# A change to a kernel

A Trainium2 kernel in raw Bass. Each change is traced through the code before it is run; then its result is given, and at the end why.

## The inputs

From the reference program:

~~~python
D_MODEL = 1024
BATCH = 1
SEQ = 256
DEPTH = 2
N_MEM = 256
HEAD_DIM = 64
MIX_WIDTH = 3 * D_MODEL // 4
MIX_HEADS = MIX_WIDTH // HEAD_DIM
MEM_HEADS = 4
MEM_WIDTH = MEM_HEADS * HEAD_DIM
NSA_KV_GROUPS = 4
NSA_GROUP_SIZE = MIX_HEADS // NSA_KV_GROUPS
KV_WIDTH = NSA_KV_GROUPS * HEAD_DIM
CMP_BLOCK = 32
CMP_STRIDE = 16
CMP_HIDDEN = 2 * HEAD_DIM
SEL_BLOCK = 64
SEL_TOPN = 16
WINDOW = 512
NSA_Q_BLOCK = 64
FORCE_SCORE = 1.0e4
NSA_IN = MIX_WIDTH + 6 * KV_WIDTH + 3 * MIX_HEADS + MEM_WIDTH
DECAY_LORA = 64
ICLR_LORA = 64
GATE_LORA = 160
RW_SHIFT = 3 * MIX_WIDTH + DECAY_LORA + ICLR_LORA + GATE_LORA
RW_IN = RW_SHIFT + MEM_WIDTH
GN_EPS = 64e-5
FFN_HIDDEN = -(-8 * D_MODEL // (3 * 256)) * 256
N_NSA = (DEPTH + 1) // 2
N_RWKV = DEPTH // 2
RMS_EPS = 1e-6
NEG_INF = -1e30
DEPTH_2 = 1
CHUNK = 128
N_SGU_GROUPS = 8
SGU_WIDTH = D_MODEL
SGU_GROUP_DIM = SGU_WIDTH // N_SGU_GROUPS
N_HEADS = 8
HEAD_DIM_2 = 128
ATTN_WIDTH = N_HEADS * HEAD_DIM_2
Q_BLOCK = 128
def setup_inputs(seed=0):
    out = dict(first_inputs(seed))
    for name, value in second_inputs(seed + 1).items():
        if name != "x":
            out[name + "_2"] = value
    return out
def setup_inputs(seed=0):
    import zlib
    import numpy as np
    out = dict(_drawn_inputs(seed))
    spreads = {}
    factors = {'norm_mem': 7.099,
     'rw_w2': 50.981,
     'rw_k_k': 24.576,
     'rw_lnx_b': 14.573,
     'nsa_gate_b': 3.416,
     'rw_a2': 3.084,
     'rw_k_a': 6.412,
     'rw_lnx_w': 7.101}
    for name, (base, spread) in spreads.items():
        noise = np.random.default_rng([zlib.crc32(name.encode()), seed]).standard_normal(out[name].shape)
        drawn = base * np.exp(spread * noise) if base else spread * noise
        out[name] = __import__('jax').numpy.asarray(drawn.astype(out[name].dtype))
    for name, factor in factors.items():
        out[name] = (out[name] * factor).astype(out[name].dtype)
    return out
~~~

## The kernel

This version passes the check below. Parts that the changes do not touch are left out, as marked.

~~~python
import math
from contextlib import ExitStack
import numpy as np
import concourse.bass as bass
from concourse import mybir
F32 = mybir.dt.float32
F32R = mybir.dt.float32r
ALU = mybir.AluOpType
ACT = mybir.ActivationFunctionType
AX = mybir.AxisListType
P = 128
D = 1024
S = 256
QT = S // P
# ... lines 15 to 20 left out
FFN = 2816
FT = FFN // P
# ... lines 23 to 26 left out
EPS = 1e-6
# ... lines 28 to 32 left out
RING = 3
SPLITS = 2
PIECES = 2
SLOT = 2048
# ... lines 37 to 65 left out
    for qt in range(QT):
# ... lines 67 to 75 left out
    for qt in range(QT):
# ... lines 77 to 103 left out
def build(nc, T, out, ctx):
# ... lines 105 to 107 left out
    def sem(name):
        if name not in sems:
            sems[name] = ctx.enter_context(nc.semaphore(name))
        return sems[name]
    CAT, cst_np = shape_constants()
    base = (nc.sbuf_base + 63) // 64 * 64
# ... lines 114 to 122 left out
    ring = place("ring", RING * SLOT)
# ... lines 124 to 149 left out
    W_HI, W_LO = 0, SPLITS * SLOT
    w_hi = place("w_hi", SPLITS * SLOT, W_HI, F32R)
# ... lines 152 to 156 left out
    x_tm = x_res.rearrange("p (q c) -> p q c", q=QT)
    tm = rows_tm.rearrange("p (q c) -> p q c", q=QT)
# ... lines 159 to 222 left out
    ssq = tiny(2 * 10).rearrange("p (r q) -> p r q", q=QT)
    rms = tiny(2 * 10).rearrange("p (r q) -> p r q", q=QT)
# ... lines 225 to 229 left out
    half_sum = tiny(4).rearrange("p (q a) -> p q a", q=QT)
    mem_fm = tuple(tiles(place(f"mem_{part}", KT * S, MEM + m * KT * S, F32R)) for m, part in enumerate(("hi", "lo")))
# ... lines 232 to 239 left out
    def sc(pr, us):
        if isinstance(us, int):
            us = slice(us, us + 1)
        part, first = (sc_parts[pr][0], 0) if us.start < 8 else (sc_parts[pr][1], 8)
# ... lines 244 to 284 left out
    gains = take(4 * D).rearrange("p (g c) -> p g c", g=4)
    GAIN = {"final_norm": 0, "sgu_norm_g_2": 1, "mix_post_g_2": 2, "ffn_post_g_2": 3}
    u_g = take(QT * D).rearrange("p (q c) -> p q c", q=QT)
# ... lines 288 to 306 left out
    bank = [ctx.enter_context(nc.psum_tensor(f"bank{i}", [P, 512], F32)) for i in range(8)]
# ... lines 308 to 364 left out
    for qt in range(QT):
# ... lines 366 to 497 left out
    assert [name for name, _ in slots].index("wo1_3") % SPLITS == EARLY_SLOT
    SCALES = ["f0", "z", "f1", "b", "f2"]
    ROW_PRODUCTS = ["wo0_3", "f0_out10", "wo1_2", "f1_out10", "wo2_3", "f2_out10"]
    slot_no = {name: n for n, (name, _) in enumerate(slots)}
    landed, total = {}, [0] * RING
# ... lines 503 to 505 left out
        landed[name] = (n % RING, total[n % RING])
    split_names = [name for name, _ in slots]
    split_no = {name: m for m, name in enumerate(split_names)}
# ... lines 509 to 515 left out
    def pieces(name):
        w = width[name] // PIECES
        return [(i * w, (i + 1) * w) for i in range(PIECES)]
    unit_done = sem("unit_done")
    slot_landed = [sem(f"slot_landed{r}") for r in range(RING)]
    bank_free = [sem(f"bank_free{b}") for b in range(8)]
    def bank_of(name, i=0):
        return bank[uses[name][i][0]]
    def filled(name):
        return unit_done, number[name] + 1
    def evacuated(name, i=0):
        b, before = uses[name][i]
# ... lines 528 to 530 left out
    def tick(own, name=None):
        name = name or own["step"]
        own["counts"][name] = own["counts"].get(name, 0) + 1
        own["last"] = (sem(name), own["counts"][name])
        return sem(name)
    def freed(own, name, i=0):
        b, before = uses[name][i]
        own["last"] = (bank_free[b], before + 1)
        return bank_free[b]
    def last(own):
        return own["last"]
# ... lines 542 to 590 left out
    def _(sp):
        sp.dma_start(x_tm, T["x"][0].rearrange("(q p) c -> p q c", p=P)).then_inc(sem("x_in"), 16)
        sp.wait_ge(sem("vec_zero"), 1)
        for dst, src in vec_loads[1::2]:
            sp.dma_start(dst, src).then_inc(sem("vec_in"), 16)
        for n, (name, loads) in enumerate(slots):
            if n >= RING:
                sp.wait_ge(sem("lo_ready"), PIECES * (n - RING + 1))
            if name == "f0_in4":
                sp.wait_ge(*filled("f0_in0"))
# ... lines 601 to 604 left out
            if name == "f1_in4":
                sp.wait_ge(unit_done, number["f1_in0"] + 1)
                for gn, g in GAIN.items():
                    src = T[gn].rearrange("(a c) -> a c", a=1) if gn == "final_norm" else T[gn]
                    sp.dma_start(gains[:, g, :], src.to_broadcast((P, D))).then_inc(sem("gains_in"), 16)
                sp.dma_start(ws_raw, T["w_spatial_2"][0].rearrange("g t s -> t g s")).then_inc(sem("ws_in"), 16)
            r = n % RING
            for dst, src in loads(ring[:, r * SLOT:(r + 1) * SLOT]):
                sp.dma_start(dst, src).then_inc(slot_landed[r], 16)
# ... lines 614 to 616 left out
            if name == "ks":
                sp.wait_ge(sem("fm_full"), 4)
                sp.dma_start(tm, T["mem"][0].rearrange("(q p) c -> p q c", p=P)).then_inc(sem("mem_in"), 16)
        for i in range(4):
            sp.wait_ge(sem("post_added"), 5 + i)
            qt, half = divmod(i, 2)
            c = slice(half * 512, (half + 1) * 512)
            sp.dma_start(out[0].rearrange("(q p) c -> p q c", p=P)[:, qt, c], tm[:, qt, c]).then_inc(sem("y_out"), 16)
        sp.wait_ge(sem("y_out"), 64)
    @block.gpsimd
    def _(pool):
        own = counter("pool_step")
# ... lines 629 to 633 left out
        for pr in PR:
            pool.wait_ge(*evacuated(f"sc{pr}_2_1"))
            for li, s in enumerate(MERGES):
                for gi in range(3):
                    n = len(MERGES) * pr + li
                    if n >= 2:
                        pool.wait_ge(*filled(f"e{(n - 2) // len(MERGES)}_{MERGES[(n - 2) % len(MERGES)]}_{gi}"))
# ... lines 641 to 644 left out
    def _(pe):
# ... lines 646 to 652 left out
        def piece(name, i):
            pe.wait_ge(sem("lo_ready"), PIECES * split_no[name] + i + 1)
        def product(o, ahl, bhl, first, final):
            pe.matmul(o, ahl[0], bhl[0], start=first, stop=False)
            pe.matmul(o, ahl[0], bhl[1], start=False, stop=False)
            return pe.matmul(o, ahl[1], bhl[0], start=False, stop=final)
        def fm_unit(name, act, half=None):
# ... lines 660 to 675 left out
        def tm_unit(name, act, half=None):
# ... lines 677 to 700 left out
        def row_unit(tag, j, n, act, rows_made=None, first=0):
            name = f"{tag}{j}"
            final = n - 1 if first == 0 else first - 1
            if rows_made is not None:
                pe.wait_ge(sem("hidden_lo"), rows_made)
            begin(name)
            w = split(name, 2)
            tile_ready(2 * j)
            def tile_product(a, qt):
                k = 2 * j + a
                for half in range(2):
                    ins = product(bank_of(f"{tag}{first}", 2 * qt + half)[:, :], [v[:, k, qt * P:(qt + 1) * P] for v in act],
                                  [v[:, a, half * 512:(half + 1) * 512] for v in w], k == 2 * first, k == 2 * final + 1)
                return ins
            if j != final:
                for a in range(2):
                    piece(name, a)
                    for qt in range(QT):
                        ins = tile_product(a, qt)
            else:
                piece(name, 1)
                for qt in range(QT):
                    for a in range(2):
                        ins = tile_product(a, qt)
                    if qt == 0:
                        ins.then_inc(sem("tile0_done"), 1)
            ins.then_inc(unit_done, 1)
# ... lines 728 to 749 stand in the diff
            fm_event[0] += 1
            for j in range(4):
                pe.wait_ge(sem(ready), value + j * step)
                for a in range(2):
                    for qt in range(QT):
                        k = 2 * j + a
                        src = tm[:, qt, k * P:(k + 1) * P]
                        ins = pe.transpose(bank[4 + j][:, a * S + qt * P:a * S + (qt + 1) * P], src, ident)
                ins.then_inc(sem("fm_full"), 1)
        def residual_to_fm(base, ready):
            fm_event[0] += 1
            for qt in range(QT):
                for half in range(2):
                    pe.wait_ge(*ready(2 * qt + half))
                    for k in range(4 * half, 4 * half + 4):
                        ins = pe.transpose(bank[base + k // 2][:, (k % 2) * S + qt * P:(k % 2) * S + (qt + 1) * P],
                                           x_tm[:, qt, k * P:(k + 1) * P], ident)
# ... lines 767 to 769 left out
        def spread_scale(tag):
            name = f"scale_{tag}"
            begin(name)
            pe.wait_ge(sem("diagonal_ready"), SCALES.index(tag) + 1)
# ... lines 774 to 779 left out
        def tile_ready(k):
            if expected[0] is not None and k % 2 == 0:
                pe.wait_ge(sem("fm_lo"), expected[0] + k // 2 + 1)
                if k == KT - 2:
                    expected[0] = None
# ... lines 785 to 820 left out
        def attention(which, between=None):
# ... lines 822 to 1315 left out
        residual_to_fm(4, lambda i: (sem("post_added"), i + 1))
        ffn("f2")
    @block.scalar
    def _(act):
        own = counter("act_step")
        tiles2 = lambda a: a.rearrange("p i t -> p (i t)")
        copy = ACT.Identity
# ... lines 1323 to 1325 left out
        for dst, src in vec_loads[0::2]:
            act.dma_start(dst, src).then_inc(sem("vec_in"), 16)
        def squares(r, src):
            if last(own):
                act.wait_ge(*last(own))
            act.activation(sbuf_p, src[:, 0, :], ACT.Square, accum_out=ssq[:, r, 0:1]).then_inc(tick(own, "sq_act"), 1)
        roots = [0]
        def root(r):
            roots[0] += 1
            act.wait_ge(sem("ms_ready"), roots[0])
            act.activation(rms[:, r, :], ssq[:, r, :], ACT.Sqrt).then_inc(tick(own, "rt_ready"), 1)
# ... lines 1337 to 1348 left out
        for dst, src in smalls:
# ... lines 1350 to 1353 left out
        def from_banks(outs, base=4):
            e = fm_event[0]
            fm_event[0] += 1
            for j in range(4):
                act.wait_ge(sem("fm_full"), 4 * e + j + 1)
                for k in (2 * j, 2 * j + 1):
                    for dst, gain in outs:
                        b = bank[base + j][:, (k % 2) * S:(k % 2 + 1) * S]
                        if gain is None:
                            ins = act.activation(dst[0][:, k, :], b, copy)
                        else:
                            ins = act.activation(dst[0][:, k, :], b, copy, scale=V(*gain(k)))
                ins.then_inc(tick(own, "fm_hi"), 1)
        split_at = [0]
        def ahead(name):
            split_to(split_end(name))
        def split_to(end):
            while split_at[0] < end:
                m = split_at[0]
                split_at[0] += 1
                new = split_names[m]
                r, v = landed[new]
                act.wait_ge(slot_landed[r], v)
                if m >= SPLITS:
                    act.wait_ge(*filled(split_names[m - SPLITS]))
                if new in MEM_UNITS:
                    w = w_hi[:, (m % SPLITS) * SLOT:(m % SPLITS + 1) * SLOT].rearrange("p (k n) -> p k n", k=KT)
                    raw = ring[:, r * SLOT:(r + 1) * SLOT].rearrange("p (k n) -> p k n", k=KT)
                    for k in range(KT):
                        ins = act.activation(w[:, k, :], raw[:, k, :], copy, scale=V("norm_mem", 8 * int(new[-1]) + k))
                        if k % (KT // PIECES) == KT // PIECES - 1:
                            ins.then_inc(tick(own, "hi_ready"), 1)
                    continue
# ... lines 1387 to 1392 stand in the diff
        def two(name):
            return bank_of(name)[:, :].rearrange("p (q c) -> p q c", q=2)
        def exps(n):
            kind, i = heads[n]
            act.wait_ge(sem("nmax_ready"), n + 1)
            if n >= 2:
                act.wait_ge(sem("pt_full"), n - 1)
            for qt, c, nk in head_parts(n)[4]:
                src = score_bank(n) if kind == "mem1" else sbuf_s[:, (n % 2) * 512:]
# ... lines 1402 to 1405 left out
        def copy_pt(n):
# ... lines 1407 to 1410 left out
            act.activation(sbuf_pt[:, (n % 2) * 512:(n % 2) * 512 + w], pt_bank[:, 0:w], copy).then_inc(tick(own, "pt_copied"), 1)
        def attention(which, between=None, to_end=False):
            st = STAGES[which]
            for n in range(st[0], st[-1] + (3 if to_end else 2)):
                if n in st:
                    exps(n)
                if to_end:
                    between(n - st[0])
                if n - 1 in st:
                    copy_pt(n - 1)
                if between and not to_end and n in st:
                    between(n - st[0])
        def high_hidden(tag, j):
            act.wait_ge(sem("hidden_ready"), hid_base[tag] + j + 1)
            act.activation(hT[0][:, j, :], hidden[:, j % 2, :], copy).then_inc(tick(own, "hidden_hi"), 1)
        def linear(names, outs):
            for name in names:
                ahead(name)
                if name in outs:
                    evac(name, *outs[name])
# ... lines 1431 to 1450 stand in the diff
        def ffn(tag, base):
            for j in range(FT):
                ahead(f"{tag}_in{j}")
                act.wait_ge(*evacuated(f"{tag}_in{j}"))
                if j >= 2:
                    act.wait_ge(sem("hidden_ready"), hid_base[tag] + j - 1)
                act.activation(silu[:, j % 2, :], scaled[:, j % 2, 0:S], ACT.Silu).then_inc(tick(own, "silu_ready"), 1)
                if j:
                    high_hidden(tag, j - 1)
            high_hidden(tag, FT - 1)
            for j in range(FT // 2 - 1):
# ... lines 1462 to 1475 left out
        def pair_copy(s):
# ... lines 1477 to 1479 left out
            for p in range(2):
                act.wait_ge(sem("pair_pt"), 2 * s + p + 1)
                act.activation(sbuf_pt[:, p * 512:p * 512 + w], bank[6 + p][:, 0:w], copy).then_inc(tick(own, "pair_copied"), 1)
        def queries(j):
            act.wait_ge(*filled(f"q{j}"))
# ... lines 1485 to 1488 left out
            ins.then_inc(freed(own, f"q{j}"), 1)
        def hidden_rows(v):
            act.wait_ge(*filled(f"hid{v}"))
            act.activation(hid[:, v, :], bank_of(f"hid{v}")[:, 0:4 * NCMP],
                           ACT.Gelu_apprx_tanh).then_inc(freed(own, f"hid{v}"), 1)
# ... lines 1494 to 1588 left out
        for j in range(3):
            for n, dst, b0 in (("w2", sg, "rw_w0"), ("a2", iclr, "rw_a0")):
                act.wait_ge(*filled(f"{n}_{j}"))
                act.activation(dst[:, 2 * j, :], bank_of(f"{n}_{j}")[:, 0:S], ACT.Sigmoid, bias=V(b0, 2 * j))
                act.activation(dst[:, 2 * j + 1, :], bank_of(f"{n}_{j}")[:, S:2 * S], ACT.Sigmoid,
                                        bias=V(b0, 2 * j + 1)).then_inc(freed(own, f"{n}_{j}"), 1)
# ... lines 1595 to 1613 left out
        def scale_gate(i):
            act.wait_ge(sem("bonus_ready"), i + 1)
            act.activation(g_fm[:, i, :], g_fm[:, i, :], copy, scale=V("rw_lnx_w", i)).then_inc(tick(own, "gate_scaled"), 1)
        for pr in PR:
            for w in range(3):
                if pr == 0 and w == 2:
                    act.wait_ge(*filled("z8"))
                    for r in PR:
                        act.activation(tt[r], C("chunk_ident").unsqueeze(1).to_broadcast((P, H, CH)), copy).then_inc(tick(own, "ident_set"), 1)
                    act.wait_ge(*filled("crT"))
                    act.activation(fm_of["wo1"][0][:, 6:8, :], two("crT"), copy).then_inc(tick(own, "cross_hi"), 1)
# ... lines 1625 to 1656 left out
        for j in range(3):
            act.wait_ge(sem("mix1_ready"), j + 1)
            act.activation(fm_of["wo1"][0][:, 2 * j:2 * j + 2, :], mix_fm[:, 2 * j:2 * j + 2, :], copy).then_inc(tick(own, "mix1_hi"), 1)
# ... lines 1660 to 1675 left out
        def rows_out(name, dst, func):
            act.wait_ge(*filled(name))
            for qt in range(QT):
                ins = act.activation(dst[:, qt, :], two(name)[:, qt, :], func, scale=row_total[:, qt:qt + 1])
            ins.then_inc(freed(own, name), 1)
        part = lambda dst, j: dst[:, :, j * 256:(j + 1) * 256]
        for j in range(4):
            ahead(f"sv{j}")
            if j == 0:
                act.wait_ge(sem("diagonal_ready"), SCALES.index("b") + 1)
# ... lines 1686 to 1700 left out
        def block2_rows(name):
            dst = {"su": u_g, "ga": sga, "gb": sgb}[name[:2]]
# ... lines 1703 to 1706 left out
            n = st[0] + m
            if n in st:
                exps(n)
            if n - 1 in st:
                copy_pt(n - 1)
            block2_rows(name)
        block2_rows("gb2")
        rows_out("gb3", part(sgb, 3), ACT.Sigmoid)
# ... lines 1715 to 1721 stand in the diff
        ahead("wo2_3")
        root(8)
        ffn("f2", 2 * FT)
        root_table()
        post_squares(1, "f2_out0", f"f2_out{FT // 2 - 1}")
    @block.vector
    def _(dve):
        own = counter("dve_step")
        flat = lambda a: a.rearrange("p i t -> p (i t)")
        norms, inverses, scales, posts = [0], [0], [0], [0]
        def mean_square(r, src):
            dve.tensor_tensor_reduce(out=sbuf_s[:, :], in0=src[:, 1, :], in1=src[:, 1, :], scale=1.0, scalar=0.0,
                                              op0=ALU.mult, op1=ALU.add, accum_out=ssq[:, r, 1:2]).then_inc(tick(own), 1)
# ... lines 1735 to 1737 left out
            dve.tensor_scalar(ssq[:, r, :], ssq[:, r, :], 1.0 / D, EPS, ALU.mult, ALU.add).then_inc(tick(own, "ms_ready"), 1)
        def inverse(r):
            inverses[0] += 1
            dve.wait_ge(sem("rt_ready"), inverses[0])
            dve.reciprocal(rms[:, r, :], rms[:, r, :]).then_inc(tick(own), 1)
# ... lines 1743 to 1746 left out
        def scale_rows(r, src, dst):
            inverse(r)
            for qt in range(QT):
                ins = dve.tensor_scalar(dst[:, qt, :], src[:, qt, :], rms[:, r, qt:qt + 1], None, ALU.mult)
            ins.then_inc(tick(own, "tm_ready"), 1)
        def scale_diagonal(scale):
            if scales[0]:
                dve.wait_ge(*filled(f"scale_{SCALES[scales[0] - 1]}"))
            scales[0] += 1
            for qt in range(QT):
                ins = dve.tensor_scalar(diagonal[:, qt, :], ident, scale[:, qt:qt + 1], None, ALU.mult)
            ins.then_inc(tick(own, "diagonal_ready"), 1)
        def scale_rows_ready(tag):
            evac(f"scale_{tag}", row_scale, bank_of(f"scale_{tag}")[:, 0:S])
# ... lines 1761 to 1784 stand in the diff
            fm_event[0] += 1
            for j in range(4):
                dve.wait_ge(sem("fm_hi"), 4 * e + j + 1)
                for k in (2 * j, 2 * j + 1):
                    for dst, gain in outs:
                        b = bank[base + j][:, (k % 2) * S:(k % 2 + 1) * S]
                        hi = dst[0][:, k, :].bitcast(F32)
                        if gain is None:
                            ins = dve.tensor_tensor(dst[1][:, k, :], b, hi, ALU.subtract)
                        else:
                            ins = dve.scalar_tensor_tensor(out=dst[1][:, k, :], in0=b, scalar=V(*gain(k)), in1=hi,
                                                           op0=ALU.mult, op1=ALU.subtract)
                ins.then_inc(tick(own, "fm_lo"), 1)
        split_at = [0]
        def ahead(name):
            split_to(split_end(name))
        def low_piece(m, i):
            r, _ = landed[split_names[m]]
            lo, hi = pieces(split_names[m])[i]
            dve.wait_ge(sem("hi_ready"), PIECES * m + i + 1)
            c = slice((m % SPLITS) * SLOT + lo, (m % SPLITS) * SLOT + hi)
            dve.tensor_tensor(w_lo[:, c], ring[:, r * SLOT + lo:r * SLOT + hi], w_hi[:, c].bitcast(F32),
                              ALU.subtract).then_inc(tick(own, "lo_ready"), 1)
        def split_to(end):
            while split_at[0] < end:
                m = split_at[0]
                split_at[0] += 1
                new = split_names[m]
                r, _ = landed[new]
                if new in MEM_UNITS:
                    wh, wl = [w[:, (m % SPLITS) * SLOT:(m % SPLITS + 1) * SLOT].rearrange("p (k n) -> p k n", k=KT) for w in (w_hi, w_lo)]
                    raw = ring[:, r * SLOT:(r + 1) * SLOT].rearrange("p (k n) -> p k n", k=KT)
                    for k in range(KT):
                        if k % (KT // PIECES) == 0:
                            dve.wait_ge(sem("hi_ready"), PIECES * m + k // (KT // PIECES) + 1)
# ... lines 1820 to 1834 left out
        def evac(name, dst, src=None):
            dve.wait_ge(*filled(name))
            dve.tensor_copy(dst, bank_of(name)[:, :] if src is None else src).then_inc(freed(own, name), 1)
        def two(name):
            return bank_of(name)[:, :].rearrange("p (q c) -> p q c", q=2)
        def product_tile(final, i):
            if i == 0:
                dve.wait_ge(sem("tile0_done"), ROW_PRODUCTS.index(final) + 1)
            if i == 2:
                dve.wait_ge(*filled(final))
        def residual(tag, final):
            for i in range(4):
                product_tile(final, i)
                o = x_tm[:, i // 2, (i % 2) * 512:(i % 2 + 1) * 512]
                dve.tensor_tensor(o, bank_of(tag, i)[:, :], o, ALU.add).then_inc(freed(own, tag, i), 1)
            dve.wait_ge(*last(own))
        def maxima(n):
# ... lines 1852 to 1860 left out
            for qt, c, nk in head_parts(n)[4]:
                o = (n % 2) * 512 + c
                dve.tensor_tensor_reduce(
                    out=sbuf_s[:, o:o + nk], in0=score_bank(n)[:, c:c + nk], in1=C("causal")[:, c:c + nk], scale=1.0,
                    scalar=-3e38, op0=ALU.add, op1=ALU.max, accum_out=nmax[:, n, qt:qt + 1]).then_inc(tick(own), 1)
            dve.wait_ge(*last(own))
            dve.tensor_scalar(nmax[:, n, :], nmax[:, n, :], -1.0, None, ALU.mult).then_inc(tick(own, "nmax_ready"), 1)
        def finish(n):
            kind, i = heads[n]
            dve.wait_ge(sem("o_full"), n + 1)
            dve.reciprocal(coef[:, n, :], rsum[:, n, :]).then_inc(tick(own), 1)
# ... lines 1872 to 1878 left out
        def attention(which, between=None, to_end=False, after=None):
# ... lines 1880 to 1891 left out
        def low_hidden(j, base):
            dve.wait_ge(sem("hidden_hi"), base + j + 1)
            dve.tensor_tensor(hT[1][:, j, :], hidden[:, j % 2, :], hT[0][:, j, :].bitcast(F32),
                              ALU.subtract).then_inc(tick(own, "hidden_lo"), 1)
        def ffn(tag, base):
            for j in range(FT):
                if j == 0:
                    scale_rows_ready(tag)
                dve.wait_ge(*filled(f"{tag}_in{j}"))
                dve.tensor_tensor(scaled[:, j % 2, :].rearrange("p (b t) -> p b t", b=2), two(f"{tag}_in{j}"), scaled_pair(),
                                  ALU.mult).then_inc(freed(own, f"{tag}_in{j}"), 1)
                ahead(f"{tag}_in{j}")
                dve.wait_ge(sem("silu_ready"), base + j + 1)
# ... lines 1905 to 1920 left out
        def lay_blocks(v):
            for gp in range(2):
                dve.wait_ge(*filled(f"dup{v}"))
# ... lines 1924 to 1932 left out
                ins.then_inc(freed(own, f"dup{v}", gp), 1)
        def pair_maxima(s):
# ... lines 1935 to 1944 left out
            for p in range(2):
                for qt, c, nk in pair_segments(s):
                    o = p * 512 + c
                    dve.tensor_tensor_reduce(
                        out=sbuf_s[:, o:o + nk], in0=bank[4 + p][:, c:c + nk], in1=C("dist")[:, c:c + nk], scale=1.0,
                        scalar=-3e38, op0=ALU.add, op1=ALU.max, accum_out=pair_max[:, s, p, qt:qt + 1]).then_inc(tick(own), 1)
# ... lines 1951 to 1954 left out
        def pair_finish(s):
            kind, i = PAIRS[s]
            dve.wait_ge(sem("pair_o"), s + 1)
            dve.reciprocal(pair_coef[:, s], pair_sum[:, s]).then_inc(tick(own), 1)
# ... lines 1959 to 1980 left out
        def compressed_softmax():
            dve.wait_ge(sem("pad_zero"), 1)
            for p in range(2):
                dve.wait_ge(*filled(f"cs{p}"))
# ... lines 1985 to 1991 left out
                ins.then_inc(freed(own, f"cs{p}"), 1)
# ... lines 1993 to 2000 left out
        def compressed_probabilities():
            dve.wait_ge(sem("ecmp_ready"), 1)
            dve.tensor_reduce(c_cmp, sv[:, :, 0:NCMP], AX.X, ALU.add).then_inc(tick(own), 1)
# ... lines 2004 to 2009 left out
            dve.reciprocal(c_cmp, c_cmp).then_inc(tick(own), 1)
# ... lines 2011 to 2014 left out
        def compressed_finish():
            part = zshift[:, 0:2 * 384].rearrange("p (b h r d) -> p b h r d", b=2, h=2, r=R)
            for j in range(4):
                qt, gp = divmod(j, 2)
                dve.wait_ge(*filled(f"oc{j}"))
                dve.tensor_tensor(part[:, j % 2],
                                  bank_of(f"oc{j}")[:, 0:384].rearrange("p (h r d) -> p h r d", h=2, r=R),
                                  cc4[:, :, qt, gp].unsqueeze(3).to_broadcast((P, 2, R, DH)),
                                  ALU.mult).then_inc(freed(own, f"oc{j}"), 1)
                dve.wait_ge(*last(own))
                dst = tm[:, qt, gp * 384:(gp + 1) * 384]
                dve.tensor_tensor(dst, dst, part[:, j % 2].rearrange("p h r d -> p (h r d)"), ALU.add).then_inc(tick(own), 1)
        def step_end(s):
            if s == 0:
                evac("kc", flat(kcvT[:, 0]))
                dve.wait_ge(*filled("glT"))
                dve.wait_ge(sem("small_in"), 16 * SMALL_DMAS)
                dve.tensor_tensor(gates, two("glT")[:, :, 0:3 * H], gate_b.unsqueeze(1).to_broadcast((P, QT, 3 * H)),
                                  ALU.add).then_inc(freed(own, "glT"), 1)
# ... lines 2034 to 2129 left out
        def prepare(step):
# ... lines 2131 to 2139 left out
            if step == 2:
                for j in range(3):
                    dve.wait_ge(*filled(f"kb_{j}"))
                    part = flat(kk[:, 2 * j:2 * j + 2, :])
                    dve.scalar_tensor_tensor(out=part, in0=part, scalar=-1.0, in1=bank_of(f"kb_{j}")[:, :],
                                             op0=ALU.mult, op1=ALU.mult).then_inc(freed(own, f"kb_{j}"), 1)
# ... lines 2146 to 2161 left out
        for part, (o, n) in ((mu_rest, VEC["rw_mu"]), (rate_rest, VEC["rw_k_a"])):
            dve.tensor_scalar(part, vec[:, o:o + n], -1.0, 1.0, ALU.mult, ALU.add).then_inc(tick(own, "rest_ready"), 1)
        mix("z9")
        mix("z10")
        dve.wait_ge(*filled("qm1"))
        dve.scalar_tensor_tensor(out=qmem[:, :].rearrange("p (b t) -> p b t", b=2), in0=two("qm1"), scalar=DH ** -0.5, in1=scaled_pair(),
                                 op0=ALU.mult, op1=ALU.mult).then_inc(freed(own, "qm1"), 1)
# ... lines 2169 to 2183 left out
        def dve_hop(hop, c):
            rq = slice((c % 2) * CH, (c % 2 + 1) * CH)
            if hop == "z":
                dve.wait_ge(*filled(f"z{c}c"))
                for p in range(2):
                    y = y0[c // 2][rq, p * 384:(p + 1) * 384]
                    dve.wait_ge(*evacuated(f"y0{c // 2}_{p}"))
                    dve.tensor_tensor(y, bank_of(f"z{c}c", p)[rq, 0:384], y, ALU.add).then_inc(freed(own, f"z{c}c", p), 1)
            if hop == "late" and c < 3:
                dve.wait_ge(*filled(f"h{c}c"))
# ... lines 2194 to 2196 left out
                if c:
                    dve.tensor_tensor(new, h, state[:, c % 2], ALU.add).then_inc(freed(own, f"h{c}c"), 1)
                    dve.wait_ge(*last(own))
                    dve.tensor_tensor(new, new, decay, ALU.mult).then_inc(tick(own, "state_ready"), 1)
                else:
                    dve.tensor_tensor(new, h, decay, ALU.mult).then_inc(freed(own, f"h{c}c"), 1)
# ... lines 2203 to 2209 left out
        def add_bonus(i):
# ... lines 2211 to 2213 left out
            dve.scalar_tensor_tensor(out=bonus[:, i, :], in0=bonus[:, i, :], scalar=V("rw_lnx_b", i), in1=g_fm[:, i, :],
                                     op0=ALU.add, op1=ALU.mult).then_inc(tick(own, "bonus_ready"), 1)
# ... lines 2216 to 2219 left out
        for pr in PR:
            for j, p in SCORE_BLOCKS:
                dve.wait_ge(*filled(f"sc{pr}_{j}_{p}"))
                u = p * NT + 2 * j
                dve.tensor_tensor(sc(pr, slice(u, u + 2)).rearrange("p u (c b) t -> p (u c) (b t)", c=2),
                                  bank_of(f"sc{pr}_{j}_{p}")[:, :].rearrange("p (c t) -> p c t", c=4),
                                  wmask, ALU.mult).then_inc(freed(own, f"sc{pr}_{j}_{p}"), 1)
# ... lines 2227 to 2231 left out
            if pr:
                dve.wait_ge(sem("cross_hi"), 1)
                dve.tensor_tensor(fm_of["wo1"][1][:, 6:8, :], two("crT"), fm_of["wo1"][0][:, 6:8, :].bitcast(F32),
                                  ALU.subtract).then_inc(freed(own, "crT"), 1)
        for pr in PR:
            for s in MERGES:
                if pr and ("e", s) in CHAIN_SLOTS:
                    dve_hop(*CHAIN_SLOTS["e", s])
                for gi in range(3):
                    name = f"t{pr}_{s}_{gi}"
                    dve.wait_ge(*filled(name))
                    us = slice(4 * gi, 4 * gi + 4)
                    dve.tensor_tensor(tt[pr][:, us, :], bank_of(name)[:, 0:4 * CH].rearrange("p (u t) -> p u t", u=4),
                                      tt[pr][:, us, :], ALU.add).then_inc(freed(own, name), 1)
# ... lines 2246 to 2265 left out
        for j in range(3):
            dve.wait_ge(*filled(f"gm_{j}"))
            t = slice(2 * j, 2 * j + 2)
            dve.scalar_tensor_tensor(out=flat(y_fm[:, t, :]), in0=bank_of(f"gm_{j}")[:, :],
                                              scalar=-1.0 / DH, in1=flat(y_fm[:, t, :]), op0=ALU.mult, op1=ALU.add).then_inc(freed(own, f"gm_{j}"), 1)
        split_to(split_no["wo1_0"] + 1)
        dve.wait_ge(*filled("gv"))
        dve.tensor_scalar(narrow[0:H, :], bank_of("gv")[0:H, 0:S], 1.0 / DH, GN_EPS,
                          ALU.mult, ALU.add).then_inc(freed(own, "gv"), 1)
# ... lines 2275 to 2287 left out
        dve.reciprocal(narrow[0:H, :], narrow[0:H, :]).then_inc(tick(own, "rstd_ready"), 1)
        weigh(1), weigh(2)
        dve.wait_ge(*last(own))
        for j in range(3):
            dve.wait_ge(*filled(f"gr_{j}"))
            ts = slice(2 * j, 2 * j + 2)
            dve.tensor_tensor(flat(y_fm[:, ts, :]), bank_of(f"gr_{j}")[:, :], flat(y_fm[:, ts, :]), ALU.mult).then_inc(freed(own, f"gr_{j}"), 1)
            dve.wait_ge(*last(own))
            dve.tensor_tensor(mix_fm[:, ts, :], y_fm[:, ts, :], bonus[:, ts, :], ALU.add).then_inc(tick(own, "mix1_ready"), 1)
# ... lines 2297 to 2309 left out
        dve.wait_ge(sem("gains_in"), 16 * len(GAIN))
# ... lines 2311 to 2313 left out
        for qt in range(QT):
# ... lines 2315 to 2320 left out
        dve.tensor_tensor(row_total, rms[:, 5, :], rms[:, 6, :], ALU.mult).then_inc(tick(own), 1)
# ... lines 2322 to 2328 left out
        for j in range(2):
            dve.wait_ge(*filled(f"wsT{j}"))
            dve.tensor_tensor(wsT[:, 4 * j:4 * j + 4, :],
                                       bank_of(f"wsT{j}")[:, :].rearrange("p (g t) -> p g t", g=4),
                                       C("tri").unsqueeze(1).to_broadcast((P, 4, P)), ALU.mult).then_inc(freed(own, f"wsT{j}"), 1)
        bnv = bn.rearrange("p (q a s) -> p q a s", q=2, a=2)
        mvv = mv[:, 0:4].rearrange("p (q s) -> p q s", q=2)
        def spatial_norm(part):
# ... lines 2337 to 2340 left out
            if part == 1:
# ... lines 2342 to 2344 left out
                dve.tensor_scalar(mv[:, 4:6], mvv[:, :, 1], EPS, None, ALU.add).then_inc(tick(own, "lnvar_ready"), 1)
            if part == 2:
                dve.wait_ge(sem("lnstd_ready"), 1)
                dve.reciprocal(mv[:, 4:6], mv[:, 4:6]).then_inc(tick(own), 1)
# ... lines 2349 to 2357 left out
        dve.wait_ge(*filled("sf"))
        dve.tensor_tensor(narrow[0:NFH], bank_of("sf")[0:NFH, 0:S], row_scale[0:NFH], ALU.mult).then_inc(freed(own, "sf"), 1)
        def queries(j):
            ahead(f"fq{j}")
            dve.wait_ge(*filled(f"fq{j}"))
            dve.scalar_tensor_tensor(out=q2[:, 2 * j:2 * j + 2, :], in0=two(f"fq{j}"), scalar=P ** -0.5, in1=scaled_pair(),
                                     op0=ALU.mult, op1=ALU.mult).then_inc(freed(own, f"fq{j}"), 1)
        queries(0)
        dve.wait_ge(*filled("sfT"))
        dve.tensor_tensor(tmpf[:, 0], two("sfT")[:, :, 0:NFH],
                                   b_forget.unsqueeze(1).to_broadcast((P, QT, NFH)), ALU.add).then_inc(freed(own, "sfT"), 1)
# ... lines 2369 to 2379 left out
        for j in range(4):
            ahead(f"fk{j}")
            dve.wait_ge(*filled(f"fk{j}"))
            dve.tensor_tensor(k2[:, 2 * j:2 * j + 2, :], two(f"fk{j}"), scaled_pair(), ALU.mult).then_inc(freed(own, f"fk{j}"), 1)
            spatial_norm(j)
            if j == 1:
                dve.wait_ge(*filled("cc"))
                dve.tensor_scalar(ccum[0:NFH, :], bank_of("cc")[0:NFH, 0:S], -1.0, None, ALU.mult).then_inc(freed(own, "cc"), 1)
        for j in range(4):
            ahead(f"fv{j}")
            dve.wait_ge(*filled(f"fv{j}"))
            for qt in range(QT):
                ins = dve.tensor_scalar(v_a[:, qt, j * 256:(j + 1) * 256], two(f"fv{j}")[:, qt, :], row_total[:, qt:qt + 1], None, ALU.mult)
            ins.then_inc(freed(own, f"fv{j}"), 1)
        def spatial_gate(js):
            for j in js:
                dve.wait_ge(*filled(f"sgu{j}"))
                qt, half = divmod(j, 2)
                dve.wait_ge(*evacuated(f"su{2 * half}")), dve.wait_ge(*evacuated(f"su{2 * half + 1}"))
                for a in range(4):
                    g = 4 * half + a
                    u = u_g[:, qt, g * P:(g + 1) * P]
                    ins = dve.scalar_tensor_tensor(out=u, in0=bank_of(f"sgu{j}")[:, a * P:(a + 1) * P],
                                                   scalar=vecs2[:, g:g + 1], in1=u, op0=ALU.add, op1=ALU.mult)
                ins.then_inc(freed(own, f"sgu{j}"), 1)
        def part(a, j):
            return a[:, :, j * 256:(j + 1) * 256]
        def gate_spatial(j):
            dve.wait_ge(*evacuated(f"ga{j}"))
            dve.wait_ge(*last(own))
            dve.tensor_tensor(part(u_g, j), part(u_g, j), part(sga, j), ALU.mult).then_inc(tick(own), 1)
        def combine(j):
            dve.wait_ge(*evacuated(f"gb{j}"))
            dve.wait_ge(*last(own))
            dve.tensor_tensor(part(tm, j), part(tm, j), part(sgb, j), ALU.mult).then_inc(tick(own), 1)
            dve.wait_ge(*last(own))
            dve.tensor_tensor(part(tm, j), part(tm, j), part(u_g, j), ALU.add).then_inc(tick(own, "tm_ready"), 1)
# ... lines 2417 to 2421 left out
            ahead(name)
            if m in (4, 5):
                spatial_gate((2 * m - 8, 2 * m - 7))
            if n - 2 in st:
                finish(n - 2)
            if m >= 5 and m < 9:
                gate_spatial(m - 5)
        combine(0), combine(1)
        ahead("gb2")
# ... lines 2431 to 2444 stand in the diff
    "rw_k_k", "rw_k_a", "rw_r_k", "rw_lnx_w", "rw_lnx_b", "final_norm", "mix_pre_g_2", "w_in_2", "b_forget_2",
    "sgu_norm_g_2", "w_spatial_2", "b_spatial_2", "w_out_2", "mix_post_g_2", "ffn_pre_g_2", "w_gate_2", "w_up_2",
    "w_down_2", "ffn_post_g_2"]
def kernel(**inputs):
    import numpy as _np
    import concourse.bacc as _bacc
    from concourse import mybir as _mybir
    from concourse.bass_utils import run_bass_kernel_spmd as _run
    nc = _bacc.Bacc("TRN2", target_bir_lowering=False, num_devices=1)
# ... lines 2454 to 2461 left out
    out = nc.dram_tensor("out_0", (1, S, D), F32, kind="ExternalOutput").ap()
# ... lines 2463 to 2465 left out
~~~

## The check

Each version is built for the chip and then run in the instruction-level simulator with its race detector on. The run must end, and the outputs must be finite and agree with the reference within bounds. A version can fail by a data race, a semaphore race, a deadlock, NaN or inf, wrong values, a read of memory that it has not written, or a refusal by the build. The simulator fills memory that was never written with NaN and refuses most reads of bytes that still belong to an earlier tile.

## Change 1, to the kernel above

~~~diff
--- before.py
+++ after.py
@@ -728,22 +728,27 @@
         def last_rows(tag, n, act, rows_made=None):
             pair = (n - 2, n - 1)
             w = {j: split(f"{tag}{j}", 2) for j in pair}
-            for qt in range(QT):
+            def last_product(j, a, qt, half):
+                k = 2 * j + a
+                return product(bank_of(f"{tag}0", 2 * qt + half)[:, :], [v[:, k, qt * P:(qt + 1) * P] for v in act],
+                               [v[:, a, half * 512:(half + 1) * 512] for v in w[j]], k == 0, k == 2 * n - 1)
+            for j in pair:
+                if rows_made is not None:
+                    pe.wait_ge(sem("hidden_lo"), rows_made + 2 * j + 2)
+                tile_ready(2 * j)
+                piece(f"{tag}{j}", 1)
+                for a in range(2):
+                    for half in range(2):
+                        ins = last_product(j, a, 0, half)
+            ins.then_inc(sem("tile0_done"), 1)
+            for half in range(2):
                 for j in pair:
-                    if qt == 0:
-                        if rows_made is not None:
-                            pe.wait_ge(sem("hidden_lo"), rows_made + 2 * j + 2)
-                        tile_ready(2 * j)
-                        piece(f"{tag}{j}", 1)
                     for a in range(2):
-                        k = 2 * j + a
-                        for half in range(2):
-                            ins = product(bank_of(f"{tag}0", 2 * qt + half)[:, :], [v[:, k, qt * P:(qt + 1) * P] for v in act],
-                                          [v[:, a, half * 512:(half + 1) * 512] for v in w[j]], k == 0, k == 2 * n - 1)
-                    if qt:
+                        ins = last_product(j, a, 1, half)
+                    if half:
                         ins.then_inc(unit_done, 1)
-                if qt == 0:
-                    ins.then_inc(sem("tile0_done"), 1)
+                if half == 0:
+                    ins.then_inc(sem("half_done"), 1)
         fm_event = [0]
         def to_fm(ready, value, step=0):
             e = fm_event[0]
@@ -1387,6 +1392,15 @@
                 for lo, hi in pieces(new):
                     act.activation(w_hi[:, (m % SPLITS) * SLOT + lo:(m % SPLITS) * SLOT + hi],
                                    ring[:, r * SLOT + lo:r * SLOT + hi], copy).then_inc(tick(own, "hi_ready"), 1)
+        def high_pieces(m, which):
+            assert m == split_at[0]
+            r, v = landed[split_names[m]]
+            act.wait_ge(slot_landed[r], v)
+            act.wait_ge(*filled(split_names[m - SPLITS]))
+            for i in which:
+                lo, hi = pieces(split_names[m])[i]
+                act.activation(w_hi[:, (m % SPLITS) * SLOT + lo:(m % SPLITS) * SLOT + hi],
+                               ring[:, r * SLOT + lo:r * SLOT + hi], copy).then_inc(tick(own, "hi_ready"), 1)
         def evac(name, dst, func=copy, scale=1.0, src=None):
             act.wait_ge(*filled(name))
             act.activation(dst, bank_of(name)[:, :] if src is None else src, func, scale=scale).then_inc(freed(own, name), 1)
@@ -1431,20 +1445,25 @@
         def root_table():
             act.wait_ge(*last(own))
             act.activation(bn[:, 1:2], C("ones")[:, 0:1], ACT.Sqrt).then_inc(tick(own), 1)
-        def post_squares(n, tag, final, between=None):
+        def post_squares(n, tag, final, after=None):
             for qt in range(QT):
-                if qt and between:
-                    ahead(between)
                 if qt == 0:
                     act.wait_ge(sem("tile0_done"), ROW_PRODUCTS.index(final) + 1)
-                else:
-                    act.wait_ge(*filled(final))
                 for half in range(2):
+                    if qt and half == 0:
+                        act.wait_ge(sem("half_done"), n + 1)
+                    if qt and half:
+                        if after:
+                            high_pieces(split_no[after], (0,))
+                        act.wait_ge(*filled(final))
                     act.wait_ge(*last(own))
                     act.activation(sbuf_p[:, half * 512:(half + 1) * 512], bank_of(tag, 2 * qt + half)[:, :], ACT.Square,
                                    accum_out=half_sum[:, qt, half:half + 1]).then_inc(tick(own, "post_squared"), 1)
                 act.wait_ge(sem("post_mean"), 2 * n + qt + 1)
                 act.activation(rms[:, 7 + 2 * n, qt:qt + 1], ssq[:, 7 + 2 * n, qt:qt + 1], ACT.Sqrt).then_inc(tick(own, "post_root"), 1)
+            if after:
+                high_pieces(split_no[after], (1,))
+                split_at[0] += 1
         def rows_ahead(tag):
             for j in range(3):
                 ahead(f"{tag}_{j}")
@@ -1715,7 +1734,7 @@
         root_table()
         from_banks([(fm_of["wo2"], None)])
         ahead("wo2_0"), ahead("wo2_1")
-        post_squares(0, "wo2_0", "wo2_3", "wo2_2")
+        post_squares(0, "wo2_0", "wo2_3", "f2_in0")
         act.wait_ge(sem("post_added"), 2)
         squares(8, x_tm)
         from_banks([(fm_of["f2"], lambda k: ("ffn_pre_g_2", k))])
@@ -1761,24 +1780,39 @@
             dve.wait_ge(*last(own))
         def scaled_pair():
             return row_scale.unsqueeze(1).to_broadcast((P, 2, S))
-        def post_norm(n, tag, gain, base, dst, between=None):
+        def post_norm(n, tag, final, gain, base, dst, after=None):
             r = 7 + 2 * n
             for qt in range(QT):
-                if qt and between:
-                    ahead(between)
+                total, first, second = ssq[:, r, qt:qt + 1], half_sum[:, qt, 0:1], half_sum[:, qt, 1:2]
+                if qt == 0:
+                    dve.wait_ge(sem("tile0_done"), ROW_PRODUCTS.index(final) + 1)
+                for half in range(2):
+                    c = slice(half * 512, (half + 1) * 512)
+                    if qt and half == 0:
+                        dve.wait_ge(sem("half_done"), n + 1)
+                    if qt and half:
+                        if after:
+                            low_piece(split_no[after], 0)
+                        dve.wait_ge(*filled(final))
+                    dve.tensor_tensor(u_g[:, qt, c], bank_of(tag, 2 * qt + half)[:, :], gains[:, GAIN[gain], c],
+                                      ALU.mult).then_inc(tick(own), 1)
+                    if half == 0:
+                        dve.wait_ge(sem("post_squared"), 4 * n + 2 * qt + 1)
+                        dve.tensor_scalar(total, first, 1.0 / D, EPS, ALU.mult, ALU.add).then_inc(freed(own, tag, 2 * qt), 1)
                 dve.wait_ge(sem("post_squared"), 4 * n + 2 * qt + 2)
-                dve.tensor_tensor(ssq[:, r, qt:qt + 1], half_sum[:, qt, 0:1], half_sum[:, qt, 1:2], ALU.add).then_inc(tick(own), 1)
                 dve.wait_ge(*last(own))
-                dve.tensor_scalar(ssq[:, r, qt:qt + 1], ssq[:, r, qt:qt + 1], 1.0 / D, EPS, ALU.mult, ALU.add).then_inc(tick(own, "post_mean"), 1)
+                dve.scalar_tensor_tensor(out=total, in0=second, scalar=1.0 / D, in1=total,
+                                         op0=ALU.mult, op1=ALU.add).then_inc(tick(own, "post_mean"), 1)
                 dve.wait_ge(sem("post_root"), 2 * n + qt + 1)
-                dve.reciprocal(rms[:, r, qt:qt + 1], rms[:, r, qt:qt + 1]).then_inc(tick(own), 1)
+                dve.reciprocal(rms[:, r, qt:qt + 1], rms[:, r, qt:qt + 1]).then_inc(freed(own, tag, 2 * qt + 1), 1)
                 dve.wait_ge(*last(own))
                 for half in range(2):
                     c = slice(half * 512, (half + 1) * 512)
-                    dve.scalar_tensor_tensor(out=u_g[:, qt, c], in0=bank_of(tag, 2 * qt + half)[:, :], scalar=rms[:, r, qt:qt + 1],
-                                             in1=gains[:, GAIN[gain], c], op0=ALU.mult, op1=ALU.mult).then_inc(freed(own, tag, 2 * qt + half), 1)
-                    dve.wait_ge(*last(own))
-                    dve.tensor_tensor(dst[:, qt, c], base[:, qt, c], u_g[:, qt, c], ALU.add).then_inc(tick(own, "post_added"), 1)
+                    dve.scalar_tensor_tensor(out=dst[:, qt, c], in0=u_g[:, qt, c], scalar=rms[:, r, qt:qt + 1], in1=base[:, qt, c],
+                                             op0=ALU.mult, op1=ALU.add).then_inc(tick(own, "post_added"), 1)
+            if after:
+                low_piece(split_no[after], 1)
+                split_at[0] += 1
         fm_event = [0]
         def from_banks(outs, base=4):
             e = fm_event[0]
@@ -2431,14 +2465,14 @@
         combine(2), combine(3)
         from_banks([(fm_of["wo2"], None)])
         ahead("wo2_0"), ahead("wo2_1")
-        post_norm(0, "wo2_0", "mix_post_g_2", x_tm, x_tm, "wo2_2")
+        post_norm(0, "wo2_0", "wo2_3", "mix_post_g_2", x_tm, x_tm, "f2_in0")
         from_banks([(fm_of["f2"], lambda k: ("ffn_pre_g_2", k))])
         mean_square(8, x_tm)
         ahead("wo2_3")
         inverse(8)
         scale_diagonal(rms[:, 8, :])
         ffn("f2", 2 * FT)
-        post_norm(1, "f2_out0", "ffn_post_g_2", x_tm, tm)
+        post_norm(1, "f2_out0", f"f2_out{FT // 2 - 1}", "ffn_post_g_2", x_tm, tm)
 INPUTS = [
     "x", "mem", "norm1", "norm_mem", "w_mem_kv", "w_o", "norm2", "w_ffn_in", "w_ffn_out", "nsa_w_in", "nsa_gate_b",
     "nsa_cmp_pos", "nsa_cmp_w1", "nsa_cmp_w2", "rw_w_in", "rw_mu", "rw_w0", "rw_w2", "rw_a0", "rw_a2", "rw_g2",
~~~

### Trace

1. The hunks, in order.
 - PE `last_rows`: tile 1 is now finished half by half. A new semaphore `half_done` rises after half 0, and `unit_done` rises twice within half 1.
 - ACT `high_pieces`: splits single pieces of one unit into `w_hi` and raises `hi_ready`.
 - ACT `post_squares`: waits `half_done` and splits f2_in0 around tile 1's half 1.
 - Call: `"wo2_2"` becomes `"f2_in0"`.
 - DVE `post_norm`: multiplies the bank by the gain into `u_g` before the rms exists. It folds the mean into two ops, frees the banks on the scalar op and the reciprocal, and adds with one fused op.
 - Two DVE calls gain `final`.

2. PE counts for wo2: `n = 4`, `pair = (2, 3)`. Tile 0 runs j=2, then j=3, over a and half, into banks 0 and 1 of the tag's four (relative numbers); then `tile0_done` rises. Tile 1 half 0 runs j=2 (k=4,5), then j=3 (k=6,7), into bank 2; `half_done` goes to 1. Half 1 fills bank 3: `unit_done` rises after j=2, then after j=3. Each output still gets the same k values, with stop at k=7, and the two units still finish in the order wo2_2, wo2_3. For f2 the pair is (9, 10), with stop at k=21. The Trainium skill's TensorE page says matmuls complete in program order, so each increment covers the products before it.

3. Can `half_done >= n + 1` be met by another product? Waits are 1 for wo2 and 2 for f2. If only these two products use `last_rows`, the counts match. The call sites are among the lines left out; `row_unit` has its own `tile0_done` branch for other products. No printed line contradicts the count, and nothing more is claimed here.

4. Split order. `high_pieces` asserts that f2_in0 is the next split. The old call `ahead("wo2_2")` sat at the same position, and the later `ahead("wo2_3")` remains. Two slots alternate, so f2_in0 takes wo2_2's slot if the names run wo2_2, wo2_3, f2_in0. `act.wait_ge(*filled(split_names[m - SPLITS]))` then waits for the j=2 increment in half 1, after the last read of wo2_2's weights. DVE's `low_piece` waits for `hi_ready`, PIECES*m+1 and then +2, and therefore follows that wait too. `split_at` moves by one on both engines. The body of `split_end` is left out.

5. Can the new splits deadlock? ACT in tile 1: `half_done`, square of half 0, piece 0, `filled(final)`, square of half 1, `post_mean`, root, piece 1. DVE in tile 1: `half_done`, product, `post_squared >= 3`, scalar op, `low_piece` 0, `filled(final)`, product, `post_squared >= 4`, mean, `post_root >= 2`, the adds, `low_piece` 1. ACT's piece 0 needs only PE and the loaded slot. PE's half 1 needs neither engine. DVE gives `post_mean` before it needs piece 1. No cycle appears; with `after=None` for f2 the same order holds without pieces.

6. The mean. For n=0, qt=0 the scalar op waits `post_squared >= 1` before reading `half_sum[:,0,0:1]`, and writes first/D + EPS to `total`. The fused op waits `post_squared >= 2` and `last(own)`, which is the half-1 product issued after the scalar op on DVE's FIFO. It yields second/D + total. For n=1, qt=1 the waits are 7 and 8. ACT reads `total` after `post_mean`. The algebra (bank*gain)*rms + base equals the earlier one, and the `u_g` writes precede the fused read with the reciprocal's wait between.

7. Bank frees. For tile half 0 the scalar op carries `freed(own, tag, 2 * qt)`; it follows DVE's bank read in FIFO order, and its `post_squared` wait covers ACT's read. Half 1 is released by the reciprocal, after `post_root`, hence after ACT's square. One increment per bank remains. `post_added` still rises four times per norm, so the `post_added >= 2` wait and SP's 5 + i keep their meaning.

8. Operands: DVE's new `tensor_tensor` takes one PSUM input and `gains` from SBUF and writes F32 `u_g`, which is legal. The fused add reads `u_g` and `base` from SBUF with a [P,1] scalar, also legal. `gains` was waited for earlier by `gains_in`. `u_g` had been consumed by `combine`, on DVE itself.

9. Who orders ACT's and DVE's accesses to one product bank? Formerly DVE first waited `dve.wait_ge(sem("post_squared"), 4 * n + 2 * qt + 2)` and only then read `bank_of(tag, 2 * qt + half)`; that put both squares of the tile before any DVE bank read. Now, in tile 0, ACT waits `tile0_done >= 5` and issues Square on bank 0. DVE waits the same `tile0_done >= 5` and issues `tensor_tensor` on bank 0. DVE's `post_squared >= 1` comes after that product, on the scalar op. Nothing runs between the engines before these reads.

10. Half 1 of tile 0: ACT squares bank 1 after its own step. DVE passes `post_squared >= 1`, meaning bank 0's square is finished, and reads bank 1 while ACT's second square is starting. Tile 1 half 0: both wait `half_done >= 1`, then both read bank 2. Half 1: both wait `filled(final)`, then both read bank 3, with piece 0 work before it on each side but no ordering between the reads. The same holds for f2 with n=1.

11. Are two reads harmless? Neither changes data, so a write-based rule would not object. The Trainium skill's PSUM page, however, says that two engines on one bank and quadrant at once raise `PSUM_COLLISION`, reads against reads included, with ScalarE and VectorE reads named and wrong data for the readers. Both accesses span 128 partitions and the same 512 columns, so all four quadrants coincide. The same page asks for semaphores by bank and quadrant. The removed wait supplied that order and no new line replaces it.

12. Weighing. Arithmetic, release counts and progress close on the printed lines; the `last_rows` call sites, the slot order and `split_end` leave a small remainder. The first meeting is tile 0 of wo2, where one `tile0_done` increment releases both engines onto one bank. The forecast is a bank conflict between ACT's Square and DVE's gain product. The remaining doubt is whether the detector counts two reads.

Verdict before the run: it fails with a data race (chance of passing: 36 in 100).

### Result

The version failed with a data race.

~~~text
PsumBankConflict: PSUM bank conflict (core 0): Activation READ(bank0) and the earlier DVE READ(bank0) both use PSUM bank 0, partitions 0-31, and nothing orders them: the earlier instruction is DVE instruction #1111 and engine Activation is only synchronized with DVE instructions through #1110.
Prior Instruction I-13950 : DVE TensorTensor wait:S[tile0_done]>=5 out=[dt.float32@arena_67_set+24576:[[28672, 128], [1, 512]]] in=[dt.float32@bank0_set:[[512, 128], [1, 512]], dt.float32@arena_67_set+22528:[[28672, 128], [1, 512]]] op=AluOpType.mult  update:S[dve_step]++1
Current Instruction I-11652 : ACT Activation wait:S[hi_ready]>=268 out=[dt.float32@sbuf_p_60_set:[[1024, 128], [1, 512]], dt.float32@small_64_set+426:[[512, 128], [1, 1]]] in=[dt.float32@bank0_set:[[512, 128], [1, 512]], 0, 1, 0] func=ActivationFunctionType.Square  update:S[post_squared]++1
~~~

## Trying a fix

Steps 9 to 11 found it. The ACT Square on bank0 (I-11652) carries only its own `hi_ready` >= 268 wait, and DVE's gain product (I-13950, #1111) carries `tile0_done` >= 5; ACT is synchronized with DVE only through #1110. Each half's product has to wait for that half's `post_squared` count.

~~~diff
--- before.py
+++ after.py
@@ -1795,10 +1795,9 @@
                             low_piece(split_no[after], 0)
                         dve.wait_ge(*filled(final))
+                    dve.wait_ge(sem("post_squared"), 4 * n + 2 * qt + half + 1)
                     dve.tensor_tensor(u_g[:, qt, c], bank_of(tag, 2 * qt + half)[:, :], gains[:, GAIN[gain], c],
                                       ALU.mult).then_inc(tick(own), 1)
                     if half == 0:
-                        dve.wait_ge(sem("post_squared"), 4 * n + 2 * qt + 1)
                         dve.tensor_scalar(total, first, 1.0 / D, EPS, ALU.mult, ALU.add).then_inc(freed(own, tag, 2 * qt), 1)
-                dve.wait_ge(sem("post_squared"), 4 * n + 2 * qt + 2)
                 dve.wait_ge(*last(own))
                 dve.scalar_tensor_tensor(out=total, in0=second, scalar=1.0 / D, in1=total,
~~~

For every tile and half of both norms the product now follows the Square on its bank, with counts 1 to 4 for n=0 and 5 to 8 for n=1. The two later waits become redundant, since the mean operations follow these waits. ACT's Squares in a tile need nothing from that tile's products, and its piece 0 needs only PE and the loaded slot, so no cycle appears. The left-out `last_rows` callers and `split_end` are the remaining risk. Chance of passing: 89 in 100.

The patched version passed the check.

The run confirms the ordering by `post_squared` for the check; the patched version was not run on a chip. The patch cures the fault: each product now follows the Square on its own bank, and each such wait is needed. It gives up the overlap of product and Square on one half and keeps the rest of the change. DVE's waits on `tile0_done`, `half_done` and `filled(final)` are now implied by the `post_squared` counts.

## Why change 1 failed

The deciding rule is the one in the Trainium skill's PSUM page: two engines on one bank and quadrant need an order even when both only read. A wait that both share on the producing matmul gives none.

Before the change, the `post_squared` wait stood ahead of every bank read of the tile in `post_norm`.

A chip would be harmed if the reads overlapped: the page reports ScalarE-read with VectorE-read raising `PSUM_COLLISION`, with mostly wrong data for the readers.

The trace in hindsight. The forecast was right. Step 9 decided it, with the bank and the `tile0_done` value; step 11 supplied the rule. The result settles step 12's doubt "whether the detector counts two reads": it does. Step 10's pairs on banks 1, 2 and 3 follow from the code but were not reported. The patched version orders all of them through `post_squared`.

Step 11 is false where it speaks of "The removed wait": the diff keeps that `post_squared` wait as an unchanged line, and what changed is that the bank reads now come before it. Step 4 is false where it says that the old `ahead("wo2_2")` "sat at the same position": it ran at the start of tile 1, before half 0, while piece 0 now comes between the halves and piece 1 at the end of the tile. Steps 3 and 4 rested partly on left-out lines: the `last_rows` call sites, the slot order and `split_end`.

To carry over. When a change moves one engine's PSUM read ahead of its wait on another engine's read of the same bank and quadrant, check that some semaphore still orders the two, since a shared wait on the producing matmul does not and two reads can also collide.
